# A change to a kernel

A Trainium2 kernel in raw Bass. Each change is traced through the code before it is run; then its result is given, and at the end why.

## The inputs

From the reference program:

~~~python
D_MODEL = 1024
BATCH = 1
SEQ = 256
DEPTH = 2
GRID_W = 64
CTX_LEN = 256
NORM_EPS = 1e-6
ROPE_THETA = 10000.0
Q_BLOCK = 128
GDN_HEADS = 8
GDN_DK = 64
GDN_DV = 64
GDN_CONV = 5
GDN_CHUNK = 64
GDN_QK_W = GDN_HEADS * GDN_DK
GDN_V_W = GDN_HEADS * GDN_DV
MLA_HEADS = 8
MLA_NOPE = 64
MLA_ROPE = 32
MLA_V = 64
MLA_Q_LORA = 256
MLA_KV_LORA = 128
NA_HEADS = 8
NA_DIM = 64
NA_WIN_H = 8
NA_WIN_W = 16
NA_W = NA_HEADS * NA_DIM
GQA_HEADS = 8
GQA_KV_HEADS = 2
GQA_DIM = 64
D_FF = -(-(8 * D_MODEL) // (3 * 256)) * 256
EVEN_SPLITS = (2 * GDN_QK_W + GDN_V_W, GDN_V_W, 2 * GDN_HEADS, 2 * GDN_HEADS, MLA_Q_LORA, MLA_KV_LORA, MLA_ROPE)
ODD_SPLITS = (NA_W, NA_W, NA_W, GQA_HEADS * GQA_DIM, GQA_KV_HEADS * GQA_DIM, GQA_KV_HEADS * GQA_DIM)
IN_EVEN = sum(EVEN_SPLITS)
IN_ODD = sum(ODD_SPLITS)
MIX_EVEN = GDN_V_W + MLA_HEADS * MLA_V
MIX_ODD = NA_W + GQA_HEADS * GQA_DIM
N_EVEN = (DEPTH + 1) // 2
N_ODD = DEPTH // 2
HEAD_DIM = 64
ATTN_WIDTH = D_MODEL // 2
KV_HEADS = 2
def setup_inputs(seed=0):
    out = dict(first_inputs(seed))
    for name, value in second_inputs(seed + 1).items():
        if name != "x":
            out[name + "_2"] = value
    return out
def setup_inputs(seed=0):
    import zlib
    import numpy as np
    out = dict(_drawn_inputs(seed))
    spreads = {}
    factors = {'mla_q_norm': 4.703,
     'mla_kv_norm': 2.98,
     'na_rpb': 12.351,
     'gqa_q_norm': 4.458,
     'gqa_k_norm': 4.477,
     'conv_ln_b_2': 4.665,
     'gdn_out_norm': 2.921}
    for name, (base, spread) in spreads.items():
        noise = np.random.default_rng([zlib.crc32(name.encode()), seed]).standard_normal(out[name].shape)
        drawn = base * np.exp(spread * noise) if base else spread * noise
        out[name] = jnp.asarray(drawn.astype(out[name].dtype))
    for name, factor in factors.items():
        out[name] = (out[name] * factor).astype(out[name].dtype)
    return out
~~~

## The kernel

This version passes the check below. Parts that the changes do not touch are left out, as marked.

~~~python
from contextlib import ExitStack
from dataclasses import dataclass
import concourse.bass as bass
from concourse import mybir
import numpy as np
F32 = mybir.dt.float32
I32 = mybir.dt.int32
ALU = mybir.AluOpType
ACT = mybir.ActivationFunctionType
AX = mybir.AxisListType.X
P = 128
D = 1024
KT = D // P
S = 256
T2 = 2 * S
GRID = 64
FF = 2816
FF2 = 4096
# ... lines 19 to 38 left out
def pack_tiles(w, tiles, rows=None):
# ... lines 40 to 181 left out
    at, out = 0, {}
# ... lines 183 to 212 left out
        self.sem, self.n = sem, 0
    def reserve(self, k):
        b = self.n
        self.n += k
        return b
def need(eng, deps):
    for sig, count in deps:
        if count > 0:
            eng.wait_ge(sig.sem, count)
class Plan:
    ENGINES = ("sync", "gpsimd", "scalar", "vector", "tensor")
    def __init__(self, nc, ctx, const_at, vector_at, n_blocks):
# ... lines 225 to 232 left out
        self.psum = ctx.enter_context(nc.psum_tensor("banks", [P, 8, 512], F32))
# ... lines 234 to 240 left out
    def counter(self, name):
        if name not in self.counters:
            self.counters[name] = Counter(self.ctx.enter_context(self.nc.semaphore(name)))
        return self.counters[name]
    def c(self, name):
        at, n = self.const_at[name]
        return self.const[:, at:at + n]
    def v(self, name):
        at, n = self.vector_at[name]
        return self.vec[:, at:at + n]
    def bank(self, n, width=512):
        return self.psum[:, n, 0:width]
# ... lines 253 to 267 left out
    def add(self, **programs):
        self.programs.append(programs)
    def in_turn(self, eng, name):
        sig = self.steps[name]
        def step(ins):
            sig.n += 1
            ins.then_inc(sig.sem, 1)
            eng.wait_ge(sig.sem, sig.n)
            return ins
        return step
def matmul_stage(K, n_m, n_k, rhs, T, evac, deps, who=None, k_ready=None, rows=None, banks=(0, 1, 2, 3), squares=False):
    who = who or (lambda m: "scalar")
    made, out = K.counter("products"), {e: K.counter(f"taken_out_by_{e}") for e in ("scalar", "vector")}
    b = made.reserve(n_m)
    after = []
# ... lines 283 to 290 left out
    def sum_squares(dve):
        for m in range(1, n_m):
# ... lines 293 to 295 left out
            dve.tensor_tensor(out=K.sums[:, 0:T], in0=K.sums[:, 0:T], in1=K.square[:, m % 2, 0:T], op=ALU.add).then_inc(added.sem, 1)
    def square(act, m, ps):
# ... lines 298 to 300 left out
    def tensor(pe):
        need(pe, deps)
        for m in range(n_m):
# ... lines 304 to 311 left out
            mm.then_inc(made.sem, 1)
    def taker(mine):
        def program(eng):
            for m in range(n_m):
                if who(m) == mine:
                    lo, hi = rows(m) if rows else (0, P)
                    eng.wait_ge(made.sem, b + m + 1)
# ... lines 319 to 325 left out
    K.add(tensor=tensor, scalar=taker("scalar"), vector=sum_squares if squares else taker("vector"))
# ... lines 327 to 332 left out
def token_stage(K, n_k, width, lhs, n_t, evac, deps, banks=(0, 1, 2, 3)):
    made, out = K.counter("products"), K.counter("taken_out_by_scalar")
# ... lines 335 to 337 left out
    def tensor(pe):
        need(pe, deps)
        for k in range(n_k):
            K.arrived(pe, first + k * n)
            for t in range(n_t):
                mm = pe.matmul(K.bank(banks[t], width), lhs(k, t), K.block(first + k * n, n)[:, 0:width], start=(k == 0), stop=(k == n_k - 1))
        mm.then_inc(made.sem, 1)
    def scalar(act):
        act.wait_ge(made.sem, b + 1)
        for t in range(n_t):
            evac(act, t, K.bank(banks[t], width)).then_inc(out.sem, 1)
    K.add(tensor=tensor, scalar=scalar)
    return [(out, e + n_t)]
def scale_stage(K, groups, T, lhs, scale, apply, deps, eps="eps", n_apply=None, src_ready=None, sums=None):
    squared, summed, rooted, applied = (K.counter(n) for n in ("squared", "summed", "rooted", "applied"))
    n = 1 if sums is not None else sum(len(g) for g in groups)
    square = K.square if T > S else K.square.rearrange("p i (j n) -> p (i j) n", n=S)
# ... lines 355 to 357 left out
    def scalar(act):
        need(act, deps)
        i = 0 if sums is None else 1
        for g, tiles in enumerate(groups):
            for t, src in enumerate(tiles if sums is None else []):
                if src_ready:
                    need(act, src_ready(t))
                if i >= n_square:
                    act.wait_ge(summed.sem, su + i - n_square + 1)
                act.activation(square[:, i % n_square, 0:T], src, ACT.Square).then_inc(squared.sem, 1)
                i += 1
            act.wait_ge(summed.sem, su + i)
            if g >= 2:
                act.wait_ge(applied.sem, ap + (g - 1) * (n_apply or len(groups)) // len(groups))
            act.activation(K.root[:, g % 2, 0:T], K.bank(4 + g % 2, T), ACT.Sqrt, bias=K.c(eps), scale=scale).then_inc(rooted.sem, 1)
    def tensor(pe):
        if sums is not None:
            need(pe, deps)
            pe.matmul(K.bank(4, T), lhs, sums, start=True, stop=True).then_inc(summed.sem, 1)
            return
        i = 0
        for g, tiles in enumerate(groups):
            if g >= 2:
                pe.wait_ge(rooted.sem, ro + g - 1)
            for t in range(len(tiles)):
                pe.wait_ge(squared.sem, sq + i + 1)
                pe.matmul(K.bank(4 + g % 2, T), lhs, square[:, i % n_square, 0:T], start=(t == 0), stop=(t == len(tiles) - 1)).then_inc(summed.sem, 1)
                i += 1
    def vector(dve):
        step = K.in_turn(dve, "vector")
        for g in range(len(groups)):
            dve.wait_ge(rooted.sem, ro + g + 1)
            r = K.inverse[:, g % 2, 0:T]
            step(dve.reciprocal(r, K.root[:, g % 2, 0:T]))
            apply(dve, g, r, lambda ins: ins.then_inc(applied.sem, 1))
    K.add(scalar=scalar, tensor=tensor, vector=vector)
    return applied, ap, [(applied, ap + (n_apply or len(groups)))]
def token_norm(K, sums, T, apply, deps):
    summed, rooted, inverted, spread, applied = (K.counter(n) for n in ("summed", "rooted", "row_inverses", "spread_inverses", "applied"))
    su, ro, iv, sp, ap = summed.reserve(1), rooted.reserve(1), inverted.reserve(1), spread.reserve(1), applied.reserve(KT)
    nt = T // P
    total, root, inverse = K.psum[:, 4, 0:nt], K.token_root[:, 0:nt], K.token_inverse[:, 0:nt]
    def scalar(act):
        act.wait_ge(summed.sem, su + 1)
        act.activation(root, total, ACT.Sqrt, bias=K.c("eps"), scale=1.0 / D).then_inc(rooted.sem, 1)
    def tensor(pe):
        need(pe, deps)
        for t in range(nt):
            mm = pe.matmul(total[:, t:t + 1], sums[:, t * P:t * P + P], K.c("ones")[:, 0:1], start=True, stop=True)
        mm.then_inc(summed.sem, 1)
        pe.wait_ge(inverted.sem, iv + 1)
        for t in range(nt):
            mm = pe.matmul(K.bank(5)[:, t * P:t * P + P], inverse[:, t:t + 1].to_broadcast([P, P]), K.c("ident"), start=True, stop=True)
        mm.then_inc(spread.sem, 1)
    def vector(dve):
        dve.wait_ge(rooted.sem, ro + 1)
        dve.reciprocal(inverse, root).then_inc(inverted.sem, 1)
        dve.wait_ge(spread.sem, sp + 1)
        apply(dve, 0, K.bank(5, T), lambda ins: ins.then_inc(applied.sem, 1))
    K.add(scalar=scalar, tensor=tensor, vector=vector)
    return applied, ap, [(applied, ap + KT)]
def root_table(K):
    K.add(scalar=lambda act: act.activation(K.spare, K.c("eps"), ACT.Sqrt))
def modulated_norm(K, h, T, lo, gain, shift, out, deps, src_ready=None, beside=None):
    shifted = K.counter("shifted")
    b = shifted.reserve(KT)
    halves = range(lo // S, 2) if T == T2 or lo else range(2)
    def apply(dve, g, r, emit):
        for k in range(KT):
            for hf in halves:
                o = hf * S - lo
                ins = dve.scalar_tensor_tensor(out=out[:, k, o:o + S], in0=h[:, k, hf * S:hf * S + S], scalar=gain(k, hf), in1=r[:, o:o + S], op0=ALU.mult, op1=ALU.mult)
            emit(ins)
    applied, ap, ready = scale_stage(K, [[h[:, k, lo:lo + T] for k in range(KT)]], T, K.c("ones"), 1.0 / D, apply, deps, n_apply=KT, src_ready=src_ready)
    if beside:
        K.add(**beside)
    if shift is None:
        return (lambda k: [(applied, ap + k + 1)]), ready
    def scalar(act):
        for k in range(KT):
            act.wait_ge(applied.sem, ap + k + 1)
            for hf in halves:
                o = hf * S - lo
                ins = act.activation(out[:, k, o:o + S], out[:, k, o:o + S], ACT.Identity, bias=shift(k, hf))
# ... lines 442 to 447 stand in the diff
        marks = K.steps["vector"]
        for k in range(KT + 1):
            if k < KT:
                for hf in halves:
                    o = hf * S - lo
                    ins = dve.scalar_tensor_tensor(out=y[:, k, o:o + S], in0=y[:, k, o:o + S], scalar=gain(k, hf), in1=r[:, o:o + S], op0=ALU.mult, op1=ALU.mult)
                ins.then_inc(marks.sem, 1)
                marks.n += 1
            if k:
                dve.wait_ge(marks.sem, marks.n - (k < KT))
                emit(dve.tensor_tensor(out=h[:, k - 1, lo:lo + T], in0=h[:, k - 1, lo:lo + T], in1=y[:, k - 1, 0:T], op=ALU.add))
    applied, ap, ready = token_norm(K, K.sums[:, 0:T], T, apply, deps)
    return ready, lambda k: [(applied, ap + k + 1)]
class Modulation:
    def __init__(self, K, layer, n, silu, mod, product_bank, turned_bank, row=None, split=None, first_bank=None):
        self.K, self.layer, self.n, self.silu, self.mod = K, layer, n, silu, mod
        self.banks, self.split, self.first_bank = (product_bank, turned_bank), split or KT, first_bank
        self.sig = [K.counter(x) for x in ("mod_product", "mod_kept", "mod_turned", "mod_added")]
        self.at = [x.reserve(m) for x, m in zip(self.sig, (KT, 2 if split else 1, 1, 1))]
        self.first = []
        if not split:
            self.reserve(0, KT)
        self.row = K.root[:, self.at[1] % 2, :] if row is None else row
    def reserve(self, lo, hi):
        for k in range(lo, hi):
            self.first.append(self.K.next_blocks(16, (self.sig[0], self.at[0] + k + 1)))
# ... lines 474 to 503 left out
    def add(self, dve):
        need(dve, self.after(2))
        bias = self.K.v("b_mod").rearrange("p (l n j m) -> p l n j m", l=2, n=3, j=4)[:, self.layer, self.n]
        two = self.K.bank(self.banks[1]).rearrange("p (m j c x) -> p j m c x", m=4, j=4, c=2)[:, :, :, :, 0]
        out = self.mod[:, self.layer, 16 * self.n:16 * self.n + 16, :].rearrange("p (j m) c -> p j m c", j=4)
        dve.tensor_tensor(out=out, in0=two, in1=bc(bias, 3, 2), op=ALU.add).then_inc(self.sig[3].sem, 1)
def first_norm(K, h, piece, gains, gain, shift, out, tokens_ready, rest_of_constants):
    counts = {"squared": KT, "summed": 1, "rooted": 1, "row_inverses": 1, "n_unit": KT, "n_gains": 1, "n_by_scalar": KT // 2, "n_by_vector": KT // 2}
    sg = {n: K.counter(n) for n in counts}
    at = {n: sg[n].reserve(c) for n, c in counts.items()}
    r = K.inverse[:, 0, :]
    halves = lambda k: [(out[:, k, hf * S:hf * S + S], gain(k, hf), shift(k, hf)) for hf in range(2)]
    def tensor(pe):
        piece.product(pe, 0, 3)
        for k in range(KT):
            pe.wait_ge(sg["squared"].sem, at["squared"] + k + 1)
            mm = pe.matmul(K.bank(5), K.c("ones"), out[:, k, :], start=(k == 0), stop=(k == KT - 1))
        mm.then_inc(sg["summed"].sem, 1)
        piece.product(pe, 3, KT)
        piece.turn(pe)
    def scalar(act):
        need(act, tokens_ready)
        for k in range(KT):
            act.activation(out[:, k, :], h[:, k, :], ACT.Square).then_inc(sg["squared"].sem, 1)
        act.wait_ge(sg["summed"].sem, at["summed"] + 1)
        act.activation(r, K.bank(5), ACT.Sqrt, bias=K.c("eps"), scale=1.0 / D).then_inc(sg["rooted"].sem, 1)
# ... lines 530 to 532 left out
        for k in range(1, KT, 2):
            act.wait_ge(sg["n_unit"].sem, at["n_unit"] + k + 1)
# ... lines 535 to 537 left out
    def vector(dve):
        dve.wait_ge(sg["rooted"].sem, at["rooted"] + 1)
        dve.reciprocal(r, r).then_inc(sg["row_inverses"].sem, 1)
        dve.wait_ge(sg["row_inverses"].sem, at["row_inverses"] + 1)
        for k in range(KT):
            dve.tensor_tensor(out=out[:, k, :], in0=h[:, k, :], in1=r, op=ALU.mult).then_inc(sg["n_unit"].sem, 1)
        piece.add(dve)
        need(dve, piece.after(3))
        gains(dve, K.in_turn(dve, "vector")).then_inc(sg["n_gains"].sem, 1)
        dve.wait_ge(sg["n_gains"].sem, at["n_gains"] + 1)
        dve.wait_ge(sg["n_unit"].sem, at["n_unit"] + KT)
# ... lines 549 to 552 left out
    K.add(tensor=tensor, scalar=scalar, vector=vector)
    return lambda k: [(sg[("n_by_vector", "n_by_scalar")[k % 2]], at[("n_by_vector", "n_by_scalar")[k % 2]] + k // 2 + 1)]
def gain_stage(K, deps, todo):
    sig = K.counter("gains")
    b = sig.reserve(1)
    def vector(dve):
        need(dve, deps)
        todo(dve, K.in_turn(dve, "vector")).then_inc(sig.sem, 1)
    K.add(vector=vector)
# ... lines 562 to 570 left out
def attention_stage(K, rounds, outs, deps, buf, beside=None):
# ... lines 572 to 574 left out
    sg = {x: K.counter(x) for x in names}
    at = {x: sg[x].reserve(c) for x, c in names.items()}
# ... lines 577 to 580 left out
    maximum, total, inverse = small[:, 0:4], small[:, 4:8], small[:, 8:12]
    def hit_kept(eng, i):
        eng.wait_ge(kept[by[i]].sem, kept_at[i])
    def take(eng, i):
# ... lines 585 to 589 left out
        o, ps = probT[:, i % 4, 0:nk, :], K.bank(4 + j, rounds[r].n).rearrange("p (k n) -> p k n", k=nk)
        ins = eng.tensor_copy(o, ps) if by[i] else eng.activation(o, ps, ACT.Copy)
        ins.then_inc(kept[by[i]].sem, 1)
    def tensor(pe):
        need(pe, deps)
        def score(r):
            x = rounds[r]
            ps = [K.bank((2 * r + j) % 4, x.n) for j in range(2)]
# ... lines 598 to 604 left out
            for j in range(2 if x.bias else 0):
                b = x.bias(j)
                w = b.shape[-1]
                pe.matmul(ps[j][:, x.n - w:x.n], K.c(x.place), b, start=False, stop=True).then_inc(sg["scores"].sem, 1)
# ... lines 609 to 664 left out
    def vector(dve):
        for r in range(len(rounds) + 2):
# ... lines 667 to 672 left out
            if r < len(rounds):
# ... lines 674 to 677 left out
                dve.reciprocal(inverse[:, s:s + 2], total[:, s:s + 2]).then_inc(sg["row_inverses"].sem, 1)
                if beside:
                    beside(dve, r)
            if r >= 5 and (r - 2) % 4 == 3:
# ... lines 682 to 685 left out
                ps, iv = (a.rearrange("p (a n) -> p a n", a=o.shape[1]) for a in (K.bank(6), spread))
                dve.tensor_tensor(out=o, in0=ps, in1=iv, op=ALU.mult).then_inc(sg["group_out"].sem, 1)
    K.add(tensor=tensor, scalar=scalar, vector=vector)
# ... lines 689 to 693 left out
    def tensor(pe):
        need(pe, deps)
        for i, (x, lo, hi, *_) in enumerate(items):
            if i >= 2:
                pe.wait_ge(done.sem, e + i - 1)
            pe.matmul(K.psum[lo:hi, 4 + i % 2, 0:T], rot[lo:hi, lo:hi], x, start=True, stop=True).then_inc(turned.sem, 1)
    def vector(dve):
        step = K.in_turn(dve, "vector")
        need(dve, deps)
        for i, (x, lo, hi, cos, sin, out) in enumerate(items):
            dve.wait_ge(turned.sem, b + i + 1)
            dve.tensor_tensor(out=tmp[lo:hi, 0, 0:T], in0=K.psum[lo:hi, 4 + i % 2, 0:T], in1=sin, op=ALU.mult)
            step(dve.tensor_tensor(out=tmp[lo:hi, 1, 0:T], in0=x, in1=cos, op=ALU.mult))
            ins = dve.tensor_tensor(out=out, in0=tmp[lo:hi, 0, 0:T], in1=tmp[lo:hi, 1, 0:T], op=ALU.add)
            ins.then_inc(done.sem, 1)
            if i < n - 1:
                dve.wait_ge(done.sem, e + i + 1)
    K.add(tensor=tensor, vector=vector)
    return [(done, e + n)]
class TokenProjection:
# ... lines 714 to 716 left out
    def __init__(self, K, x, n_k, token_sums, weight_sums, y, k_ready, groups, ahead=1, half=1, turned=(5, 6, 7, 3), junk=None, sets_free=(), banks=None, behind=None):
        self.K, self.n, self.k_ready, self.groups = K, n_k // 2, k_ready, groups
# ... lines 719 to 722 left out
        self.bank = {i: K.bank(b) for i, b in (banks or self.BANK).items()}
        n = self.n
        counts = {"f_weights": n, "f_tokens": len(groups), "f_products": n + 5, "f_first": 1, "f_quarters": 4}
        self.sg = {c: K.counter(c) for c in counts}
        self.at = {c: self.sg[c].reserve(x) for c, x in counts.items()}
# ... lines 728 to 733 left out
    def reserve_tail(self):
        counts = {"squared": 4, "summed": 1, "rooted": 2, "row_inverses": 2, "taken_out_by_vector": 3, "taken_out_by_scalar": 1, "turned": KT, "applied": KT}
# ... lines 736 to 743 left out
    def add_weights(self, dve, p, name="vector"):
        K, sg = self.K, self.sg
# ... lines 746 to 758 left out
    def add_tokens(self, dve, g, name="vector"):
        lo, hi = self.groups[g]
        need(dve, self.k_ready(2 * hi - 1))
        step = self.K.in_turn(dve, name)
        a11, a12, a21, a22 = (a[:, lo:hi] for a in (self.a11, self.a12, self.a21, self.a22))
        s1, s2, s4 = self.s[g]
        step(dve.tensor_tensor(out=s1, in0=a21, in1=a22, op=ALU.add))
        step(dve.tensor_tensor(out=a21, in0=a11, in1=a21, op=ALU.subtract))
        step(dve.tensor_tensor(out=s2, in0=s1, in1=a11, op=ALU.subtract))
        dve.tensor_tensor(out=s4, in0=a12, in1=s2, op=ALU.subtract).then_inc(self.sg["f_tokens"].sem, 1)
# ... lines 769 to 771 left out
        K, n = self.K, self.n
# ... lines 773 to 786 left out
        return pe.matmul(self.bank[i], left, b, start=(p == 0), stop=(p == n - 1))
# ... lines 788 to 823 left out
    def roots(self, act):
        sg, y = self.sg, self.y
        sums, partial, root = self.K.token_sum, self.K.token_partial, self.K.token_root[:, 0:2]
        for j, q in enumerate((0, 3, 2, 1)):
# ... lines 828 to 830 left out
            act.activation(self.junk[:, j % 2], y[:, q], ACT.Square, accum_out=sums[:, q:q + 1]).then_inc(sg["squared"].sem, 1)
            if j >= 2:
# ... lines 833 to 835 left out
                act.activation(root[:, half:half + 1], sums[:, q:q + 1], ACT.Sqrt, bias=partial[:, half:half + 1], scale=1.0 / D).then_inc(sg["rooted"].sem, 1)
    def scale_second(self, act):
        sg, y, inverse = self.sg, self.y, self.K.token_inverse[:, 0:2]
        need(act, [self.hit("row_inverses", 2)])
        act.activation(y[:, 1], y[:, 1], ACT.Copy, scale=inverse[:, 0:1]).then_inc(sg["taken_out_by_scalar"].sem, 1)
    def combine(self, dve):
        sg, y, bank = self.sg, self.y, self.bank
        sums, partial = self.K.token_sum, self.K.token_partial
        step = self.K.in_turn(dve, "vector")
        add = lambda q, x, i: dve.tensor_tensor(out=y[:, q], in0=y[:, x], in1=bank[i], op=ALU.add)
# ... lines 846 to 857 left out
        dve.tensor_scalar(partial, sums[:, 0:4:3], 1.0 / D, EPS, ALU.mult, ALU.add).then_inc(sg["summed"].sem, 1)
        need(dve, [self.final(3)])
        add(1, 1, 3).then_inc(sg["f_quarters"].sem, 1)
    def scale(self, dve):
        sg, y = self.sg, self.y
        root, inverse = self.K.token_root[:, 0:2], self.K.token_inverse[:, 0:2]
        for half in (1, 0):
            iv = inverse[:, half:half + 1]
            need(dve, [self.hit("rooted", 2 - half)])
            dve.reciprocal(iv, root[:, half:half + 1]).then_inc(sg["row_inverses"].sem, 1)
            need(dve, [self.hit("row_inverses", 2 - half)])
            for q in (2, 3) if half else (0,):
                dve.tensor_scalar(y[:, q], y[:, q], iv, None, ALU.mult).then_inc(sg["taken_out_by_vector"].sem, 1)
    def residual(self, dve, h, gain, tiles):
        lo = self.half * S
        for k in tiles:
            need(dve, [self.hit("turned", k // 2 * 2 + 2)])
            x = h[:, k, lo:lo + S]
            dve.scalar_tensor_tensor(out=x, in0=self.tile(k), scalar=gain(k, self.half), in1=x, op0=ALU.mult, op1=ALU.add).then_inc(self.sg["applied"].sem, 1)
    def run(self, h, gain, banks_free):
        self.reserve_tail()
        def tensor(pe):
            self.pairs(pe, 0, self.n - 2, {3: banks_free})
            self.last(pe)
            self.turn(pe, range(KT))
        def vector(dve):
            for p in range(2, self.n):
                self.add_weights(dve, p)
            self.combine(dve)
            self.scale(dve)
            self.residual(dve, h, gain, range(KT))
        K = self.K
        K.add(tensor=tensor, scalar=self.norm, vector=vector)
# ... lines 891 to 895 left out
class ContextKeys:
    def __init__(self, K, u, gk, gv):
        self.K, self.u, self.gk, self.gv = K, u, gk, gv
        self.made = K.counter("products")
        self.at = self.made.reserve(2)
# ... lines 901 to 912 left out
    def early_keys(self, ready):
        def tensor(pe):
            need(pe, ready(KT - 1))
            self.keys(pe, 0, self.K.bank(0)).then_inc(self.made.sem, 1)
        return tensor
    def early_values(self, pe):
        self.values(pe, range(2), (1, 2)).then_inc(self.made.sem, 1)
    def take_early(self, act):
        out = self.out
        act.wait_ge(self.made.sem, self.at + 1)
        act.activation(self.gk[:, 0, 0:S], self.K.bank(0, S), ACT.Copy).then_inc(out.sem, 1)
        act.wait_ge(self.made.sem, self.at + 2)
# ... lines 925 to 931 left out
    def late_keys(self):
        K = self.K
        made, out = K.counter("products"), K.counter("taken_out_by_scalar")
        m, o = made.reserve(1), out.reserve(1)
        def scalar(act):
            act.wait_ge(made.sem, m + 1)
            act.activation(self.gk[:, 0, S:], K.bank(7, S), ACT.Copy).then_inc(out.sem, 1)
        K.add(tensor=lambda pe: self.keys(pe, S, K.bank(7)).then_inc(made.sem, 1), scalar=scalar)
        return [(out, o + 1)]
    def late_values(self, banks_free):
        K = self.K
        made, out = K.counter("products"), K.counter("taken_out_by_scalar")
        m, o = made.reserve(1), out.reserve(1)
        K.hold(self.first, (made, m + 1))
        def tensor(pe):
            need(pe, banks_free)
            self.values(pe, range(2, 4), (5, 6)).then_inc(made.sem, 1)
        def scalar(act):
            act.wait_ge(made.sem, m + 1)
            for t in range(2):
                ins = act.activation(self.gv[:, 2 + t], K.bank(5 + t, P), ACT.Copy)
            ins.then_inc(out.sem, 1)
        K.add(tensor=tensor, scalar=scalar)
        return [(out, o + 1)]
class WideOut:
    def __init__(self, K, R, mix, piece):
        self.K, self.piece, self.u = K, piece, R.u.rearrange("p (k n) -> p k n", k=KT)
# ... lines 959 to 970 left out
        self.squares = R.y[:, 0:2048].rearrange("p (k n) -> p k n", k=KT)
# ... lines 972 to 975 left out
    def run(self, h, gain, next_gain, next_shift, attention_done):
        K, a, b, u, piece = self.K, self.a, self.b, self.u, self.piece
        a.reserve_tail()
        counts = {"squared": KT, "summed": 1, "rooted": 1, "n_unit": KT, "shifted": KT}
        sg = {c: K.counter(c) for c in counts}
        at = {c: sg[c].reserve(x) for c, x in counts.items()}
        b.reserve_tail()
        hit = lambda name, i: (sg[name], at[name] + i)
        self.unit, self.unit_at, self.shifted, self.next_shift = sg["n_unit"], at["n_unit"], sg["shifted"], next_shift
        root, inverse = K.root[:, 0, 0:S], K.inverse[:, 0, 0:S]
        def tensor(pe):
# ... lines 987 to 1021 left out
            def sums(pe):
                for k in range(KT):
                    need(pe, [hit("squared", k + 1)])
                    mm = pe.matmul(K.bank(3, S), K.c("ones"), self.squares[:, k], start=(k == 0), stop=(k == KT - 1))
                mm.then_inc(sg["summed"].sem, 1)
# ... lines 1027 to 1038 left out
                act.activation(self.squares[:, k], h[:, k, 0:S], ACT.Square).then_inc(sg["squared"].sem, 1)
            b.take_first(act)
            need(act, [hit("summed", 1)])
            act.activation(root, K.bank(3, S), ACT.Sqrt, bias=K.c("eps"), scale=1.0 / D).then_inc(sg["rooted"].sem, 1)
# ... lines 1043 to 1049 left out
                    dve.scalar_tensor_tensor(out=u[:, k, 0:S], in0=h[:, k, 0:S], scalar=next_gain(k, 0), in1=inverse, op0=ALU.mult, op1=ALU.mult).then_inc(sg["n_unit"].sem, 1)
# ... lines 1051 to 1078 left out
        K.add(tensor=tensor, scalar=scalar, vector=vector)
# ... lines 1080 to 1083 left out
        self.K, self.wide, self.u = K, wide, R.u.rearrange("p (k n) -> p k n", k=KT)
# ... lines 1085 to 1099 left out
        self.squares = R.y[:, 0:2048].rearrange("p (k n) -> p k n", k=KT)
    def run(self, h, gain, next_gain, next_shift, banks_free, keys):
        K, a, b, u, n = self.K, self.a, self.b, self.u, self.a.n
        a.reserve_tail()
        counts = {"squared": KT, "summed": 1, "rooted": 1, "applied": KT, "shifted": KT}
        sg = {c: K.counter(c) for c in counts}
        at = {c: sg[c].reserve(x) for c, x in counts.items()}
        b.reserve_tail()
        hit = lambda name, i: (sg[name], at[name] + i)
        root, inverse = K.root[:, 0, 0:S], K.inverse[:, 0, 0:S]
# ... lines 1110 to 1122 left out
            mm.then_inc(sg["summed"].sem, 1)
# ... lines 1124 to 1132 left out
                act.activation(self.squares[:, k], h[:, k, 0:S], ACT.Square).then_inc(sg["squared"].sem, 1)
            need(act, [hit("summed", 1)])
            act.activation(root, K.bank(3, S), ACT.Sqrt, bias=K.c("eps"), scale=1.0 / D).then_inc(sg["rooted"].sem, 1)
            for k in range(KT):
                need(act, [hit("applied", k + 1)])
                act.activation(u[:, k, 0:S], u[:, k, 0:S], ACT.Identity, bias=next_shift(k, 0)).then_inc(sg["shifted"].sem, 1)
# ... lines 1139 to 1165 left out
        K.add(tensor=tensor, scalar=scalar, vector=vector)
        return (lambda k: [hit("shifted", k + 1)]), *b.done()
def feed_forward(K, u, T, n_f, hidden, tmp, deps, k_ready, parts):
    made, gated, mixed = K.counter("pairs"), K.counter("gated"), K.counter("hidden")
# ... lines 1170 to 1173 left out
    def tensor(pe):
        need(pe, deps)
        for i in range(2 * n_f):
            if i >= 4:
                pe.wait_ge(mixed.sem, h + i // 2 - 1)
            for k in range(KT):
                if i == 0:
                    need(pe, k_ready(k))
                K.arrived(pe, first[i] + k)
                mm = pe.matmul(K.bank(i % 4, T), K.block(first[i] + k), u[:, k, 0:T], start=(k == 0), stop=(k == KT - 1))
            mm.then_inc(made.sem, 1)
    def scalar(act):
        for f in range(n_f):
            act.wait_ge(made.sem, b + 2 * f + 1)
            if f >= 2:
                act.wait_ge(mixed.sem, h + f - 1)
            act.activation(tmp[:, f % 2, 0:T], K.bank(2 * f % 4, T), ACT.Silu).then_inc(gated.sem, 1)
    groups = [(lo, min(lo + 4, n_f // 2)) for lo in range(0, n_f // 2, 4)]
    sums, weight_sums, y = parts
    down = TokenProjection(K, hidden, n_f, by_group(sums, groups), weight_sums, y, lambda k: [(mixed, h + k + 1)], groups)
    def vector(dve):
        for f in range(n_f):
            dve.wait_ge(gated.sem, g + f + 1)
            dve.wait_ge(made.sem, b + 2 * f + 2)
            dve.tensor_tensor(out=hidden[:, f, 0:T], in0=K.bank((2 * f + 1) % 4, T), in1=tmp[:, f % 2, 0:T], op=ALU.mult).then_inc(mixed.sem, 1)
            if f == n_f - 2:
                down.add_weights(dve, 0)
            if f % 8 == 7 or f == n_f - 1:
                down.add_tokens(dve, f // 8)
        down.add_weights(dve, 1)
    K.add(tensor=tensor, scalar=scalar, vector=vector)
# ... lines 1205 to 1208 left out
        self.K, self.u, self.n = K, u, n_f
        self.hidden, self.t, self.s, self.z, self.p1 = hidden, token_sums, sums, quarters, first_out
        counts = {"f_weights": n_f, "f_tokens": 4, "f_products": n_f, "f_first": n_f, "f_quarters": n_f, "f_gate": n_f // 2, "f_hidden": n_f // 2}
        self.sg = {c: K.counter(c) for c in counts}
        self.at = {c: self.sg[c].reserve(x) for c, x in counts.items()}
# ... lines 1214 to 1223 left out
        K, sg, at = self.K, self.sg, self.at
# ... lines 1225 to 1240 left out
        K, sg, at, H, u, n = self.K, self.sg, self.at, self.H, self.u, self.n
# ... lines 1242 to 1283 left out
        def scalar(act):
            for p in range(n):
                act.wait_ge(sg["f_products"].sem, at["f_products"] + p + 1)
                if p:
                    act.wait_ge(sg["f_quarters"].sem, at["f_quarters"] + p)
                act.activation(self.p1, self.outs(p)[1], ACT.Copy).then_inc(sg["f_first"].sem, 1)
                if p % 2 == 0:
                    act.wait_ge(sg["f_quarters"].sem, at["f_quarters"] + p + 1)
                    act.activation(self.hidden[:, p:p + 2, :].rearrange("p f n -> p (f n)"), z[:, 0:4].rearrange("p i n -> p (i n)"), ACT.Silu).then_inc(sg["f_gate"].sem, 1)
# ... lines 1293 to 1326 left out
        K.add(tensor=tensor, scalar=scalar, vector=vector)
# ... lines 1328 to 1350 left out
    sg = {n: K.counter(n) for n in per}
    at = {n: sg[n].reserve(c * NP) for n, c in per.items()}
# ... lines 1353 to 1668 left out
    K.add(tensor=tensor, scalar=scalar, vector=vector, gpsimd=gpsimd)
    return [(sg[n], at[n] + per[n] * NP) for n in ("g_o_out", "g_uw_out")] + fills[-1].after(3)
def even_projections(K, R, u, k_ready, qkvT, gate, qd, kvd, kpe, ktok, vtok, pads, conv, narrow, low_squares):
# ... lines 1672 to 1675 left out
    NF = 19
    counts = {"e_gates": 1, "e_product": NF, "e_taken": NF, "e_cleared": 1, "e_conv": 12, "e_silu": 12, "e_square": 8, "e_sum": 8, "e_root": 8,
              "e_unit": 8, "e_turned": 8, "e_turn_out": 8, "e_narrow": 1, "e_spread": 1, "e_key": 1, "e_shifted": 1, "e_soft": 1, "e_decay": 1,
              "e_cumsum": 1, "e_diff": 1, "e_factors": 1, "e_last": 1, "e_rows": 1, "e_small": 2, "e_low_square": 2, "e_low_sum": 2, "e_low_root": 2, "e_low": 2}
# ... lines 1680 to 1921 left out
    def tensor(pe):
        for i in range(4):
            pe.wait_ge(squared.sem, sq + i + 1)
            pe.matmul(K.bank(4 + i), K.c("halves"), squares[i], start=True, stop=True).then_inc(summed.sem, 1)
    def scalar(act):
        need(act, deps)
        for i in range(4):
            act.activation(squares[i], O[:, i, :], ACT.Square).then_inc(squared.sem, 1)
        for i in range(4):
            act.wait_ge(summed.sem, su + i + 1)
            act.activation(roots[i], K.bank(4 + i), ACT.Sqrt, bias=K.c("eps"), scale=1.0 / 64).then_inc(rooted.sem, 1)
# ... lines 1933 to 1943 left out
def even_mixer(K, R, u, k_ready, mod_pieces):
    T = T2
# ... lines 1946 to 1984 left out
    O = B["O"]
# ... lines 1986 to 2002 left out
def latent_up(K, qd, kvd, kpe, q, k, values, tmp, deps, banks_free, normalise):
# ... lines 2004 to 2011 left out
    lat = slice(S, T2)
# ... lines 2013 to 2043 left out
    def scalar(act):
        for h in range(HEADS):
            act.wait_ge(sg["l_products"].sem, at["l_products"] + h + 1)
            act.activation(q[0:96, h, :], K.psum[0:96, h % 4, :], ACT.Copy, scale=96 ** -0.5).then_inc(sg["l_taken"].sem, 1)
        for m in range(4):
            act.wait_ge(sg["l_products"].sem, at["l_products"] + HEADS + m + 1)
            act.activation(k[0:64, 2 * m, :], K.bank(m)[0:64], ACT.Copy)
            act.activation(k[0:64, 2 * m + 1, :], K.bank(m)[64:128], ACT.Copy).then_inc(sg["l_taken"].sem, 1)
        act.wait_ge(sg["l_products"].sem, at["l_products"] + 13)
        for t in range(4):
            act.activation(values[:, t], K.bank(t), ACT.Copy).then_inc(sg["l_taken"].sem, 1)
# ... lines 2055 to 2081 left out
def head_squares(K, gq, gk, deps):
    made = K.counter("h_squares")
    b = made.reserve(2)
    def scalar(act):
        need(act, deps)
        act.activation(K.square.rearrange("p i n -> p (i n)"), gq.rearrange("p i n -> p (i n)"), ACT.Square).then_inc(made.sem, 1)
        act.activation(K.inverse[:, 1], gk[:, 0], ACT.Square).then_inc(made.sem, 1)
    K.add(scalar=scalar)
    return [(made, b + 2)]
def head_norms(K, gq, gk, scaled_gain, tmp, squares_made):
    counts = {"h_sums": 1, "h_roots": 1, "h_normed": 2, "h_turned": 1, "h_roped": 1}
    sg = {n: K.counter(n) for n in counts}
    at = {n: sg[n].reserve(c) for n, c in counts.items()}
    lat = slice(S, T2)
    cos, sin = K.c("gqa_cos"), K.c("gqa_sin")
    flat = K.root.rearrange("p i n -> p (i n)")
    def sums(pe):
        need(pe, squares_made)
        for i in range(2):
            pe.matmul(K.bank(4 + i), K.c("halves"), K.square[:, i], start=True, stop=True)
        pe.matmul(K.bank(6), K.c("halves"), K.inverse[:, 1], start=True, stop=True).then_inc(sg["h_sums"].sem, 1)
    def scalar(act):
        act.wait_ge(sg["h_sums"].sem, at["h_sums"] + 1)
        act.activation(flat, K.psum[:, 4:6, :].rearrange("p i n -> p (i n)"), ACT.Sqrt, bias=K.c("eps"), scale=1.0 / 64)
        act.activation(K.inverse[:, 0], K.bank(6), ACT.Sqrt, bias=K.c("eps"), scale=1.0 / 64).then_inc(sg["h_roots"].sem, 1)
# ... lines 2107 to 2138 left out
def odd_mixer(K, R, B, keys, u, deps, k_ready, table_loaded, ahead):
    nq, gq, nk, gk, nv, gv, buf, tmp = B.nq, B.gq, B.nk, B.gk, B.nv, B.gv, B.attention, B.tmp
    lat = slice(S, T2)
# ... lines 2142 to 2156 left out
    rounds = [Round(q=lambda j, i=i, t=t: nq[part(j), i, t * P:t * P + P], k=lambda j, i=i: nk[part(j), i, :],
                    v=lambda j, kt, i=i: nv[:, kt, 64 * (2 * i + j):64 * (2 * i + j) + 64], n=T2,
                    bias=lambda j, i=i, t=t: table[:, 2 * i + j, t, :], place="mirror") for i in range(4) for t in range(2)]
# ... lines 2160 to 2177 left out
    def vector(dve):
        need(dve, deps)
        step = K.in_turn(dve, "vector")
        flat = R.table.rearrange("p h t (r c) -> p (h t r) c", c=64)
        step(dve.scalar_tensor_tensor(out=flat, in0=flat, scalar=1.0, in1=bc(K.c("window"), 1, 64), op0=ALU.mult, op1=ALU.mult))
        dve.tensor_tensor(out=flat, in0=flat, in1=bc(K.c("outside"), 1, 64), op=ALU.add).then_inc(done.sem, 1)
    K.add(vector=vector)
    return [(done, db + 1)]
def position_tables(K, R, deps):
# ... lines 2187 to 2193 left out
    def vector(dve):
        need(dve, deps)
        step = K.in_turn(dve, "vector")
        step(dve.tensor_copy(ang, R.positions))
        step(dve.tensor_scalar(ang, ang, K.c("dsa_freq"), None, ALU.mult))
        step(dve.tensor_scalar(turns, ang, 1.0 / two_pi, 12582912.0, ALU.mult, ALU.add))
        step(dve.tensor_scalar(turns, turns, 12582912.0, None, ALU.subtract))
        for part in (c1, c2, c3):
            step(dve.scalar_tensor_tensor(out=ang, in0=turns, scalar=-part, in1=ang, op0=ALU.mult, op1=ALU.add))
        dve.tensor_scalar(ang, ang, 3.1415925, -3.1415925, ALU.min, ALU.max).then_inc(a.sem, 1)
    def scalar(act):
        act.wait_ge(a.sem, ab + 1)
        K.in_turn(act, "scalar")(act.activation(quarter, ang, ACT.Abs))
        act.activation(R.dsa_sin, ang, ACT.Sin)
        act.activation(R.dsa_cos, quarter, ACT.Sin, bias=K.c("half_pi"), scale=-1.0).then_inc(b.sem, 1)
    K.add(vector=vector, scalar=scalar)
    return [(b, sb + 1)]
def sparse_mixer(K, R, layer, u, deps, k_ready, ahead):
# ... lines 2212 to 2237 left out
    counts = {"in_product": len(tiles), "in_taken": len(tiles), "in_cleared": 1, "in_rotated": 8, "in_roped": 8, "in_dots": 8, "in_relu": 8,
# ... lines 2239 to 2249 left out
    def tensor(pe):
        need(pe, deps)
        def project(m):
            name, _ = tiles[m]
# ... lines 2254 to 2353 left out
    def scalar(act):
        act.wait_ge(sg["in_cleared"].sem, at["in_cleared"] + 1)
        def take(m):
            name, i = tiles[m]
            ps = K.bank(m % 2, S)
# ... lines 2359 to 2374 left out
        def rectify(i):
            act.wait_ge(sg["in_dots"].sem, at["in_dots"] + i + 1)
            if i >= 2:
                act.wait_ge(sg["in_added"].sem, at["in_added"] + i - 1)
            act.activation(relu[:, i % 2], dot_banks(i), ACT.Relu).then_inc(sg["in_relu"].sem, 1)
        for m in range(len(tiles)):
            take(m)
            if m == 12:
                act.wait_ge(sg["in_centred"].sem, at["in_centred"] + 1)
                act.activation(K.square[:, 0:2, 0:S], xc, ACT.Square).then_inc(sg["in_squared"].sem, 1)
# ... lines 2385 to 2389 left out
            elif m == 14:
                act.wait_ge(sg["in_variance"].sem, at["in_variance"] + 1)
                act.activation(K.root[:, 0, 0:S], K.bank(7, S), ACT.Sqrt, bias=K.c("ln_eps"), scale=1.0 / 256).then_inc(sg["in_root"].sem, 1)
# ... lines 2393 to 2411 left out
    def vector(dve):
# ... lines 2413 to 2435 left out
        def add(i):
            dve.wait_ge(sg["in_relu"].sem, at["in_relu"] + i + 1)
            for j in range(2):
                for t in range(2):
                    base = work[t] if i or j else causal[:, t, 0:P * (t + 1)]
# ... lines 2441 to 2451 left out
        def normalise():
            dve.wait_ge(sg["in_root"].sem, at["in_root"] + 1)
            step(dve.reciprocal(K.inverse[:, 0, 0:S], K.root[:, 0, 0:S]))
            dve.tensor_tensor(out=xc, in0=xc, in1=bc(K.inverse[:, 0, 0:S], 1, 2), op=ALU.mult).then_inc(sg["in_normed"].sem, 1)
# ... lines 2456 to 2489 left out
    rounds = [Round(q=lambda j, i=i, t=t: q[part(j), i, t * P:t * P + P], k=lambda j, t=t: kk[part(j), 0, 0:P * (t + 1)],
                    v=lambda j, kt: values[:, kt, 64 * j:64 * j + 64], n=P * (t + 1),
                    bias=lambda j, t=t: mask[:, t, 0:P * (t + 1)]) for t in range(2) for i in range(4)]
# ... lines 2493 to 2496 left out
def program(nc, weights, const, vectors, x, p_in, rows, rpb, positions, out, const_at, vector_at, n_blocks):
    with ExitStack() as ctx:
# ... lines 2499 to 2561 left out
        def gain(layer, s):
            return lambda k, hf: gains[:, layer, s, k, hf:hf + 1]
        def shift(layer, part):
            return lambda k, hf: mod[:, layer, 8 * part + k, hf:hf + 1]
        kr = first_norm(K, h, Modulation(K, 0, 0, silu, mod, 4, 6), gain_products(0, (0,)), gain(0, 0), shift(0, 0), u, have, rest_of_constants)
# ... lines 2567 to 2580 left out
        class OutProjection:
# ... lines 2582 to 2586 left out
            def ahead(self, ready):
# ... lines 2588 to 2591 left out
                def sums(pool):
                    need(pool, ready)
                    to.add_weights(pool, 0, "gpsimd")
                    if n == 2:
                        to.add_tokens(pool, 0, "gpsimd")
                    to.add_weights(pool, 1, "gpsimd")
                K.add(gpsimd=sums)
            def run(self, gain, r):
                self.last += r
                to = self.to
                def sums(dve):
                    need(dve, r)
                    dve.wait_ge(to.sg["f_weights"].sem, to.at["f_weights"] + 2)
                    if self.n_early == 2:
                        dve.wait_ge(to.sg["f_tokens"].sem, to.at["f_tokens"] + 1)
                    for g in range(1 if self.n_early == 2 else 0, 2):
                        to.add_tokens(dve, g)
                K.add(vector=sums)
                root_table(K)
                return to.run(h, gain, r)
        token_y = R.y[:, 0:4 * 512].rearrange("p (q n) -> p q n", q=4)
        for layer in range(2):
            T, lo = (T2, 0) if layer == 0 else (S, S)
            if layer == 1:
                early = keys.reserve_taken()
                kr, _ = modulated_norm(K, h, S, S, gain(1, 0), shift(1, 0), u[:, :, S:], [], tiles, beside={"tensor": keys.early_values, "scalar": keys.take_early})
                R.mixed = R.arena[:, 10820:10820 + KT * S].rearrange("p (k n) -> p k n", k=KT)
                wo = OutProjection(R.mixed, [(0, 3), (3, 4)], 3, (R.u, R.y[:, 2048:]))
                r = odd_mixer(K, R, odd, keys, u, r + early, kr, table_loaded, wo.ahead)
                r, tiles = wo.run(gain(1, 1), r)
            beside = {"tensor": lambda pe: last_piece.product(pe, 7, 8), "scalar": lambda act: out_even.shift(act, range(4, 8))}
            kr, _ = modulated_norm(K, h, S, S, gain(layer, 2), shift(layer, 3), u if layer else u[:, :, S:], [], tiles, beside=None if layer else beside)
            if layer == 0:
# ... lines 2625 to 2629 left out
            if layer == 0:
                down = WideDown(K, R, wide, wide_hidden, FF // P, (s0, s1), quarters)
                r = wide.run(context_ready, kr, last_piece.after(1), {"tensor": last_piece.turn, "vector": last_piece.add, "done": last_piece.after(3)}, down)
                gain_stage(K, last_piece.after(3), gain_products(1, (0, 1, 2, 3)))
                root_table(K)
                odd = odd_buffers(K, R)
                keys = ContextKeys(K, u, odd.gk, odd.gv)
                _, r, tiles = down.run(h, gain(0, 3), gain(1, 0), shift(1, 0), r, keys)
                table_loaded = bias_load(K, R, rpb, r)
            else:
                fa = Area(R.arena)
                hidden, tmp = fa.get(22, T), fa.get(2, T)
                parts = [fa.get(11, P) for _ in range(3)], [[fa.get(512) for _ in range(4)] for _ in range(2)], token_y
                down, r = feed_forward(K, u, T, FF // P, hidden, tmp, [], kr, parts)
                root_table(K)
                r, tiles = down.run(h, gain(layer, 3), r)
        lat = h[:, :, S:T2]
        pT = R.u[:, KT * S:KT * S + 4 * S].rearrange("p (l k n) -> p l k n", l=2, k=2)
        p_ready = K.counter("ple_loaded")
        pb = p_ready.reserve(16)
        r0 = r
        def load_p(pool):
            need(pool, r0)
            pool.dma_start(pT, p_in).then_inc(p_ready.sem, 16)
# ... lines 2654 to 2659 stand in the diff
                return lambda k, hf: K.v(name)[:, 8 * layer + k:8 * layer + k + 1]
            kr, _ = modulated_norm(K, h, S, S, plain("norm_mix_pre"), None, u2, [], tiles)
# ... lines 2662 to 2673 stand in the diff
            weight_sums = [[fa.get(512) for _ in range(4)] for _ in range(2)]
# ... lines 2675 to 2690 stand in the diff
            root_table(K)
            def embed(dve, m, ps):
                K.in_turn(dve, "vector")(dve.tensor_tensor(out=y2[:, m, :], in0=y2[:, m, :], in1=ps, op=ALU.mult))
                return dve.tensor_tensor(out=lat[:, m, :], in0=lat[:, m, :], in1=y2[:, m, :], op=ALU.add)
            embedded = K.counter("taken_out_by_vector")
            tiles = lambda k, base=embedded.n: [(embedded, base + k + 1)]
            r = matmul_stage(K, KT, 2, lambda k, layer=layer: pT[:, layer, k, :], S, embed, r + [(p_ready, pb + 16)], who=lambda m: "vector")
        stored = K.counter("stored")
        final = r
        def store(sp):
            need(sp, final)
            sp.dma_start(out, lat).then_inc(stored.sem, 16)
            sp.wait_ge(stored.sem, 16)
        assert K.taken == n_blocks, (K.taken, n_blocks)
        block = ctx.enter_context(nc.Block())
        @block.sync
        def _(sp):
            for c in range(K.n_chunks):
                if c >= RING:
                    need(sp, [K.last_use[c - RING]])
                sp.dma_start(K.ring[:, c % RING, :], weights[c]).then_inc(K.chunk_arrived[c % RING].sem, 16)
            store(sp)
        @block.gpsimd
        def _(pool):
# ... lines 2715 to 2718 left out
        def _(act):
# ... lines 2720 to 2723 left out
        def _(dve):
# ... lines 2725 to 2728 left out
        def _(pe):
# ... lines 2730 to 2732 left out
def kernel(**inputs):
    import concourse.bacc as bacc
    from concourse.bass_utils import run_bass_kernel_spmd
    x = {k: np.asarray(v) for k, v in inputs.items()}
# ... lines 2737 to 2742 left out
    const_at, n_const = layout({k: v.shape[1] for k, v in parts.items()})
# ... lines 2744 to 2760 left out
~~~

## The check

Each version is built for the chip and then run in the instruction-level simulator with its race detector on. The run must end, and the outputs must be finite and agree with the reference within bounds. A version can fail by a data race, a semaphore race, a deadlock, NaN or inf, wrong values, a read of memory that it has not written, or a refusal by the build. The simulator fills memory that was never written with NaN and refuses most reads of bytes that still belong to an earlier tile.

## Change 1, to the kernel above

~~~diff
--- before.py
+++ after.py
@@ -442,6 +442,32 @@
             ins.then_inc(shifted.sem, 1)
     K.add(scalar=scalar)
     return (lambda k: [(shifted, b + k + 1)]), [(shifted, b + KT)]
+def postponed_norm(K, h, gain, out, src_ready):
+    counts = {"squared": KT, "summed": KT, "rooted": 1, "shifted": KT}
+    sg = {c: K.counter(c) for c in counts}
+    at = {c: sg[c].reserve(x) for c, x in counts.items()}
+    square = K.square.rearrange("p i (j n) -> p (i j) n", n=S)
+    root, inverse = K.root[:, 0, 0:S], K.inverse[:, 0, 0:S]
+    def scalar(act):
+        for k in range(KT):
+            need(act, src_ready(k))
+            if k >= 4:
+                act.wait_ge(sg["summed"].sem, at["summed"] + k - 3)
+            act.activation(square[:, k % 4], h[:, k], ACT.Square).then_inc(sg["squared"].sem, 1)
+        act.wait_ge(sg["summed"].sem, at["summed"] + KT)
+        act.activation(root, K.bank(4, S), ACT.Sqrt, bias=K.c("eps"), scale=1.0 / D).then_inc(sg["rooted"].sem, 1)
+    def tensor(pe):
+        for k in range(KT):
+            pe.wait_ge(sg["squared"].sem, at["squared"] + k + 1)
+            pe.matmul(K.bank(4, S), K.c("ones"), square[:, k % 4], start=(k == 0), stop=(k == KT - 1)).then_inc(sg["summed"].sem, 1)
+    def vector(dve):
+        for k in range(KT):
+            need(dve, src_ready(k))
+            dve.tensor_scalar(out[:, k], h[:, k], gain(k, 1), None, ALU.mult).then_inc(sg["shifted"].sem, 1)
+        dve.wait_ge(sg["rooted"].sem, at["rooted"] + 1)
+        K.in_turn(dve, "vector")(dve.reciprocal(inverse, root))
+    K.add(scalar=scalar, tensor=tensor, vector=vector)
+    return lambda k: [(sg["shifted"], at["shifted"] + k + 1)]
 def residual(K, h, T, lo, y, gain, deps):
     halves = range(lo // S, 2)
     def apply(dve, g, r, emit):
@@ -2654,6 +2680,7 @@
         K.add(gpsimd=load_p)
         u2 = R.u[:, 0:KT * S].rearrange("p (k n) -> p k n", k=KT)
         y2 = R.y[:, 0:KT * S].rearrange("p (k n) -> p k n", k=KT)
+        downs = {}
         R.mix2 = R.m[:, 0:KT * S].rearrange("p (k n) -> p k n", k=KT)
         for layer in range(2):
             def plain(name, layer=layer):
@@ -2662,12 +2689,18 @@
             wo = OutProjection(R.mix2, [(0, 2), (2, 4)], 2, (R.arena[:, SPARSE_ATTENTION:],))
             r = sparse_mixer(K, R, layer, u2, r, kr, wo.ahead)
             r, tiles = wo.run(plain("norm_mix_post"), r)
-            kr, _ = modulated_norm(K, h, S, S, plain("norm_mlp_pre"), None, u2, [], tiles)
+            kr = postponed_norm(K, lat, plain("norm_mlp_pre"), u2, tiles)
             hidden = R.arena[:, 0:FF2 // P * S].rearrange("p (k n) -> p k n", n=S)
             sqd = K.counter("hidden_squared")
-            made = K.counter("taken_out_by_scalar")
+            made = K.counter("taken_out_by_vector")
             base = made.n
-            r = matmul_stage(K, FF2 // P, KT, lambda k: u2[:, k, :], S, lambda e, m, ps: e.activation(hidden[:, m, :], ps, ACT.Relu), [], k_ready=kr)
+            def rectify(dve, m, ps, hidden=hidden, layer=layer):
+                if m % 8 == 1 and m > 1:
+                    downs[layer].add_tokens(dve, m // 8 - 1)
+                if m == FF2 // P - 1:
+                    downs[layer].add_weights(dve, 0)
+                return dve.scalar_tensor_tensor(out=hidden[:, m, :], in0=ps, scalar=0.0, in1=K.inverse[:, 0, 0:S], op0=ALU.max, op1=ALU.mult)
+            r = matmul_stage(K, FF2 // P, KT, lambda k: u2[:, k, :], S, rectify, [], k_ready=kr, who=lambda m: "vector")
             qb = sqd.reserve(FF2 // P)
             K.next_blocks(-K.taken % CB, r[0])
             fa = Area(R.arena[:, FF2 // P * S:])
@@ -2675,16 +2708,15 @@
             token_sums = [fa.get(16, P)] + [a.rearrange("p (i n) -> p i n", i=16) for a in (R.y[:, KT * S:2 * KT * S], R.m[:, 0:KT * S])]
             groups = [(4 * g, 4 * g + 4) for g in range(4)]
             down = TokenProjection(K, hidden, FF2 // P, by_group(token_sums, groups), weight_sums, token_y, lambda k, qb=qb: [(sqd, qb + k + 1)], groups)
-            def squares(dve, base=base, hidden=hidden, down=down):
+            def squares(act, base=base, hidden=hidden, qb=qb):
                 for m in range(FF2 // P):
-                    dve.wait_ge(made.sem, base + m + 1)
-                    dve.tensor_tensor(out=hidden[:, m, :], in0=hidden[:, m, :], in1=hidden[:, m, :], op=ALU.mult).then_inc(sqd.sem, 1)
-                    if m == FF2 // P - 2:
-                        down.add_weights(dve, 0)
-                    if m % 8 == 7:
-                        down.add_tokens(dve, m // 8)
+                    act.wait_ge(made.sem, base + m + 1)
+                    act.activation(hidden[:, m, :], hidden[:, m, :], ACT.Square).then_inc(sqd.sem, 1)
+            def sums(dve, down=down):
+                down.add_tokens(dve, 3)
                 down.add_weights(dve, 1)
-            K.add(vector=squares)
+            downs[layer] = down
+            K.add(scalar=squares, vector=sums)
             root_table(K)
             r, tiles = down.run(h, plain("norm_mlp_post"), r)
             r = matmul_stage(K, KT, KT, lambda k: lat[:, k, :], S, lambda e, m, ps: e.activation(y2[:, m, :], ps, ACT.Sigmoid), [], k_ready=tiles)
~~~

### Trace

**Step 1. Hunks in order.**
- Hunk 1 adds `postponed_norm`. It touches counters `squared`, `summed`, `rooted` and `shifted`, four 256-wide slots of `K.square`, `K.root[:,0,0:S]`, `K.inverse[:,0,0:S]`, PSUM bank 4 and the `out` buffer.
- Hunk 2 adds the dictionary `downs`.
- Hunk 3 calls `postponed_norm(K, lat, ...)`, moves the up-projection evacuation from ScalarE to VectorE (`rectify`), makes `made` the counter `taken_out_by_vector`, and puts `add_tokens` 0 to 2 and `add_weights(0)` inside `rectify`.
- Hunk 4 moves squaring to ScalarE and leaves `add_tokens(3)` and `add_weights(1)` in `sums` on VectorE.

**Step 2. Is the algebra the same?** Before, `u2 = h*gain*r` and hidden = relu(W u2)². Now `u2 = h*gain`, and evacuation gives max(ps,0)·r, squared afterwards. r depends on the token alone and is positive, so it passes through both the contraction and the relu. The ones matmul puts each token's total on all 128 partitions, so `K.inverse[:, 0, 0:S]` is [128, 256] with tokens on the free axis. `ps` is [128 features, 256 tokens], so the axes match. Scale 1/D and `eps` equal those passed before, and the data is fp32.

**Step 3. Shapes and operand rules.** `lat = h[:, :, S:T2]`, so `h[:, k]` is [128, 256]. `gain(k, 1)` reaches `plain`, which ignores hf and returns [P,1]. `tensor_scalar(..., gain, None, ALU.mult)` has the form used in `scale`. `scalar_tensor_tensor` takes `ps` from PSUM and the inverse from SBUF. The Trainium skill's PSUM page allows one PSUM tensor input for VectorE, and exactly one is present. The output is fp32 SBUF.

**Step 4. ScalarE and TensorE in the norm.** k=0..3: ScalarE waits `src_ready(k)` and squares into slots 0..3. k=4 waits summed ≥ su+1, meaning matmul 0 has read slot 0. k=7 waits su+4, for slot 3. TensorE at k waits squared sq+k+1 and increments summed. ScalarE then waits su+8 before Sqrt reads bank 4. No slot is overwritten early, and the bank is read only after the last sum.

**Step 5. Can VectorE's early write of u2 hit a reader?** It formerly waited for `rooted`; now only `need(dve, src_ready(k))`. The earlier readers of u2 are the sparse mixer's projections. `tiles` comes from `wo.run`, whose residual waits on `turned`. That follows scaling of the quarters, all products, and so the mixer whose output is multiplied. The readers are therefore finished by applied k=0. RAW on `lat` is closed by the same wait, since `applied` is attached to the residual that writes tile k.

**Step 6. Can the up matmul now start too early?** TensorE m=0 needs only shifted at+1 for k=0, and no `rooted`. It writes bank 0. Residuals of tiles 1..7 read turned banks, by default `turned=(5, 6, 7, 3)`, and ScalarE's square of tile 7, which the norm's last matmul waits for, comes after the last of them. Bank 0 is not one of them. Bank 3 is first written at m=3, after m=0 waited shifted at+8, which needed applied for tile 7. Product-bank readers in `combine` precede `turned`. The norm uses bank 4, also outside the turned set.

**Step 7. Bank 4 reuse.** Formerly `u2` implied that Sqrt had read bank 4. Now VectorE waits `rooted` before its first evacuation, and TensorE must see evacuations before reusing banks from m=4. `down` products come later still, behind the up matmuls on TensorE. So Sqrt is long finished.

**Step 8. Is the inverse complete when rectify reads it?** `K.in_turn(dve, "vector")(dve.reciprocal(inverse, root))` increments and waits before `rectify` at m=0. This is the semaphore the Trainium skill's VectorE page demands for a same-engine read-after-write. Between that point and m=31, the printed code puts nothing on `K.inverse`: `add_tokens` uses hidden and `self.s`, and `root_table` writes `K.spare`. The unprinted body of `add_weights` was used before but not beside a live inverse; its class is given `weight_sums` for its results.

**Step 9. Handshake by hand.** `base = made.n` is taken before `matmul_stage` reserves, the idiom of `embedded`.
- m=0: VectorE writes hidden 0, count base+1; ScalarE squares it, sqd = qb+1.
- m=9: `add_tokens(0)` waits `k_ready(7)`, qb+8. ScalarE needs base+8, from evacuations 0..7, all issued already (0..8).
- m=17: group 1 needs qb+16, and 0..16 are out. m=25: group 2 needs qb+24, and 0..24 are out.
- After m=31: group 3 needs qb+32.

ScalarE never waits for something behind the waiting VectorE instruction, so there is no cycle. Group g alters only tiles 8g..8g+7 in place, all squared by then.

**Step 10. `add_weights(0)` before evacuation 31.** Could the weight arrive only after that evacuation? The padding blocks, if there are any, carry `r[0]`, the evacuation count, on the last up chunk. The first down chunk c waits `last_use[c - RING]`, an earlier chunk unless RING is 1. Earlier up chunks are released by products; product 32 needs bank 3 free from m=27. RING and CB are not printed, but a multi-slot ring leaves no cycle.

**Step 11. What is r[0]?** With all tiles on VectorE, `r[0]` should be the vector count. The return (lines 327 to 332) is left out. Were it a fixed scalar entry, and were there padding blocks, the last chunk could be released early. The other vector-only call in the kernel passes its `r` on as ordinary deps, which does not decide the order of entries. This remains open.

**Step 12. Semaphores and names.** `shifted` was raised by ScalarE in earlier norms and is now raised by VectorE. Its earlier waits were met long before, and `tiles` follows them causally. `sqd` is raised only by ScalarE now. `taken_out_by_vector` gets three more in `reserve_tail`, reserved after this stage and issued after it. `downs[layer]` is filled before the block emits programs, and `layer` and `hidden` are bound as defaults. `f_tokens` still rises 0,1,2,3 and `f_weights` 0,1.

**Step 13. Down projection against late evacuations.** `pairs` waits `banks_free` at product 3, as `{3: banks_free}` shows. Early products could already start before evacuation 31 in the old order. Their banks are unchanged. `hidden` tiles of a group are final once `f_tokens` rises.

**Step 14. Weighing.** No printed line yields a fault. The riskiest new access is `rectify` reading `K.inverse` while the up matmul runs without waiting for the reciprocal; the `in_turn` wait on the reciprocal closes it. The remaining doubt is the unseen `r[0]` and ring size. The forecast is a pass.

Verdict before the run: it passes the check (chance of passing: 82 in 100).

### Result

The version deadlocked.

~~~text
DeadlockException: Deadlock detected!
simulate(): machine quiescent with 27 timeline(s) still parked — deadlock:
  core 0 I-14387: parked on SemWait { wait: SyncWait { sync_type: semaphore, id: 213, ant_name: Some("shifted"), wait_mode: sem_ge_imm, wait_value: Some(49), wait_reg: None }, receive_overhead_ns: 12 }
  core 0 I-2312: parked on SemWait { wait: SyncWait { sync_type: semaphore, id: 210, ant_name: Some("taken_out_by_vector"), wait_mode: sem_ge_imm, wait_value: Some(22), wait_reg: None }, receive_overhead_ns: 8 }
  core 0 I-408: parked on SemWait { wait: SyncWait { sync_type: semaphore, id: 214, ant_name: Some("products"), wait_mode: sem_ge_imm, wait_value: Some(19), wait_reg: None }, receive_overhead_ns: 0 }
[cut]
~~~

## Trying a fix

The first wait, `shifted` at 49, is TensorE's `need` on `kr(0)` in the first up-projection. Printed reservations before `postponed_norm` are three shifted `modulated_norm` calls, `WideOut.run` and `WideDown.run`: 40, all raised. The `norm_mix_pre` call then runs `b = shifted.reserve(KT)` and returns at `shift is None`, raising nothing. So `at["shifted"]` is 48 while the semaphore holds 40; VectorE's eight increments bring it only to 48. `taken_out_by_vector` at 22 is likely `squares` waiting for evacuation 0, after seven projections' 21 counts. The reservation was harmless until the change reused `shifted` in `postponed_norm` after a plain norm. A repair must keep reservations equal to increments below every count that is waited on. Mending `modulated_norm` also covers the second layer's `norm_mix_pre`.

~~~diff
--- before.py
+++ after.py
@@ -421,5 +421,5 @@
 def modulated_norm(K, h, T, lo, gain, shift, out, deps, src_ready=None, beside=None):
     shifted = K.counter("shifted")
-    b = shifted.reserve(KT)
+    b = shifted.reserve(0 if shift is None else KT)
     halves = range(lo // S, 2) if T == T2 or lo else range(2)
     def apply(dve, g, r, emit):
~~~

The first postponed norm now starts at 40, so its waits run from 41 to 48 and VectorE's eight increments meet them. The second starts at 48 and ends at 56. Shifted calls keep their numbers, and `b` is unused where `shift` is None. No new semaphore or storage is needed. The deadlock hid everything from the first up-projection on, so the left-out order behind `r[0]` and the ring's release remain the main doubts. Chance of passing: 87 in 100.

The patched version passed the check.

The run confirms that, with this reservation mended, every wait is met; the patched version was not run on a chip. The patch cures the fault, keeps the whole change, adds no order and gives up no overlap. By the same count, a counter of its own in `postponed_norm` would also have served. The cause's "all raised" rests partly on left-out lines: the increments of `shifted` in `WideOut.run` are not printed. Its 21 counts for seven projections are likewise likely, not shown.

## Why change 1 failed

The deciding rule comes from the code: waits are absolute totals, so a wait can be met only if the counts reserved below its number are matched by increments. Before the change the gap did no harm, because both shiftless norms returned waits on `applied` and nothing later waited on `shifted`. A chip would hang too (not run): the wait is unsatisfiable, which the Trainium skill's page on debugging hangs lists as a kernel-level cause.

The trace in hindsight. Step 12 went wrong. It said of `shifted` that "Its earlier waits were met long before, and `tiles` follows them causally", and so tested only whether old waits could be disturbed. It assumed that every reserved count had been raised. Step 6 took "shifted at+1" as reachable by the first `tensor_scalar` without working out `at`. Step 14 then said "No printed line yields a fault", although `modulated_norm`, its early return, `reserve` and the plain call before the sparse mixer are all printed.

Step 9 found no cycle in the handshake. That count holds, but it starts from an evacuation that never happens, and a wait can be unsatisfiable without any cycle. The doubts about `r[0]` in step 11 and the ring in step 10 were not the cause; the patched version leaves both as they were and passes.

To carry over. When a change makes new code wait on an existing counter with absolute totals, add up all earlier reservations and all earlier increments of it, early returns included. A reservation with no increment is harmless only until someone waits past it.
